# A change to a kernel

A Trainium2 kernel in raw Bass. Each change is traced through the code before it is run; then its result is given, and at the end why.

## The inputs

From the reference program:

~~~python
D_MODEL = 2048
BATCH = 1
SEQ = 256
DEPTH = 1
N_MEM = 256
N_MIXERS = 2
EXPAND = 2
INNER = EXPAND * D_MODEL
XA_HEADS = 4
XA_WIDTH = INNER // 4
XA_DIM = XA_WIDTH // XA_HEADS
MIX_WIDTH = INNER - XA_WIDTH
DN_HEAD_DIM = 128
DN_V_HEADS = MIX_WIDTH // DN_HEAD_DIM
DN_QK_HEADS = DN_V_HEADS // 2
DN_QK_WIDTH = DN_QK_HEADS * DN_HEAD_DIM
DN_CONV = 4
DN_CHUNK = 64
DN_MIX_COLS = 2 * DN_QK_WIDTH + MIX_WIDTH + 2 * DN_V_HEADS
DN_PROJ = DN_MIX_COLS + XA_WIDTH + INNER
SB_HEAD_DIM = 128
SB_HEADS = MIX_WIDTH // SB_HEAD_DIM
SB_BLOCK = 128
SB_MIX_COLS = 3 * MIX_WIDTH
SB_PROJ = SB_MIX_COLS + XA_WIDTH + INNER
EPS = 1e-6
D_MIX = D_MODEL
D_POOL = D_MIX // 2
POOL_WINDOWS = (2, 4, 8, 16)
N_POOL_GROUPS = len(POOL_WINDOWS)
POOL_GROUP = D_POOL // N_POOL_GROUPS
D_ATTN = D_MIX - D_POOL
N_HEADS = 8
HEAD_DIM = D_ATTN // N_HEADS
IDX_HEADS = 16
IDX_DIM = 64
INDEXER_SCALE = (IDX_HEADS * IDX_DIM) ** -0.5
MAX_TOPK = 256
Q_BLOCK = 128
N_BUCKETS = 32
MAX_DISTANCE = 128
def setup_inputs(seed=0):
    out = dict(first_inputs(seed))
    for name, value in second_inputs(seed + 1).items():
        if name != "x":
            out[name + "_2"] = value
    return out
def setup_inputs(seed=0):
    import zlib
    import numpy as np
    out = dict(_drawn_inputs(seed))
    spreads = {}
    factors = {'mem_norm_g': 8.0,
     'xa_q_norm_g': 8.0,
     'xa_k_norm_g': 8.0,
     'dn_out_norm_g': 3.756,
     'ln2_b_2': 2.79}
    for name, (base, spread) in spreads.items():
        noise = np.random.default_rng([zlib.crc32(name.encode()), seed]).standard_normal(out[name].shape)
        drawn = base * np.exp(spread * noise) if base else spread * noise
        out[name] = __import__('jax').numpy.asarray(drawn.astype(out[name].dtype))
    for name, factor in factors.items():
        out[name] = (out[name] * factor).astype(out[name].dtype)
    return out
~~~

## The kernel

This version passes the check below. Parts that the changes do not touch are left out, as marked.

~~~python
import math
from contextlib import ExitStack
from itertools import chain
import numpy as np
import concourse.bass as bass
from concourse import mybir
F = mybir.dt.float32
R = mybir.dt.float32r
U32 = mybir.dt.uint32
ALU = mybir.AluOpType
ACT = mybir.ActivationFunctionType
AX = mybir.AxisListType
# ... lines 13 to 16 left out
ND, NS = 192, 64
# ... lines 18 to 33 left out
VEC = {}
# ... lines 35 to 40 left out
def constants():
# ... lines 42 to 62 left out
    inv = np.stack([1.0 / np.minimum(np.arange(256) + 1, w) for w in (2, 4, 8, 16)]).astype(np.float32)
    inv = np.ascontiguousarray(np.broadcast_to(inv.reshape(1, 1024), (128, 1024)))
    dist = np.maximum(255 - np.arange(384), 0)
    d = np.maximum(dist, 1).astype(np.float32)
    large = 16 + (np.log(d / np.float32(16)) / np.float32(math.log(8.0)) * np.float32(16)).astype(np.int32)
    bucket = np.where(dist < 16, dist, np.minimum(large, 31))
    hot = (np.arange(32)[:, None] == bucket[None, :]).astype(np.float32)
    return c, inv, hot
KV, AB_, XQ_, QK_, VZ, WO, KIWI, QI_, KQ, V2, PU, WO2, WQ, PEER = (
    0, 16, 17, 25, 49, 105, 137, 138, 146, 162, 170, 178, 194, 210)
NUNIT = 466
WIDE = 276
# ... lines 75 to 80 stand in the diff
    return sum(slot(m) == slot(n) for m in range(n + 1))
FILLED = [16 * fills(n) for n in range(NUNIT)]
def before(n):
    return n - NRAW if n < WIDE else None if n == WIDE else n - NRAW - 1
def split(q):
    return q + 1 - min(max(q + 1 - 2 * PEER, 0), 128)
# ... lines 87 to 102 left out
CHUNKS = [list(range(4)), list(range(4, 8)), [10, 12, 14, 16], [18, 20, 22, 24], [26, 28, 30], [11, 13, 15, 17],
          [19, 21, 23, 25], [27, 29, 31], [8, 9]]
AT_CHUNK = [c for c, zs in enumerate(CHUNKS) for _ in zs]
# ... lines 106 to 114 left out
    def wait_ge(self, sem, n):
        if self.passed.get(sem.name, 0) < n:
            self.passed[sem.name] = n
            self.e.wait_ge(sem, n)
# ... lines 119 to 124 left out
def drain(g):
    for _ in g:
        pass
def together(a, b, k=1):
    for _ in a:
        for _ in range(k):
            next(b, None)
    drain(b)
class Plan:
    def __init__(self, steps):
        self.steps = steps
    def do(self, name, *at):
        if name in self.steps:
            self.steps[name](*at)
    def unit(self, n, per=12, later=None):
        for h in range(2):
            if later is None:
                self.do("prep", 2 * n + h)
            else:
                later.append(2 * n + h)
            for part in range(24 // per):
                self.do("mm", n, h, part, per)
                yield
# ... lines 148 to 155 left out
    def units(self, first, count, out):
        for i in range(count):
            yield from self.unit(first + i)
            self.do(out, i)
# ... lines 160 to 284 left out
        for _ in range(WAITS[0]):
# ... lines 286 to 291 left out
        for _ in range(WAITS[1]):
# ... lines 293 to 304 left out
        for _ in range(WAITS[2]):
            yield
        self.do("dn_yss", g)
        for _ in range(WAITS[3]):
# ... lines 309 to 321 left out
        for _ in self.qk_norm(st):
# ... lines 323 to 460 left out
    def peer(self, half, st):
# ... lines 462 to 511 left out
        else:
            drain(st["sparse"])
    def run(self):
        do = self.do
# ... lines 516 to 518 left out
        drain(self.units(AB_, 1, "ab_out"))
        together(self.small_gates(), self.units(XQ_, 8, "xq_out"), 4)
        together(self.cross(), self.units(QK_, 24, "qk_out"), 3)
        self.mix()
# ... lines 523 to 534 stand in the diff
                    for p in range(2):
                        do("index", 2 * i - 2 + part, p)
                elif part < 2:
                    do(("bias", "ki_turn")[part])
            if i < 8:
                do("qi_out", i)
            else:
                do("kq_out", 0)
        for i in range(16):
            if i:
                drain(self.unit(KQ + i))
# ... lines 546 to 559 left out
        drain(stats)
# ... lines 561 to 570 left out
        drain(self.pair(WQ))
        do("qe_out", 0)
        do("qe_out", 1)
        for i in range(2, 16):
# ... lines 575 to 582 left out
            if i == 4:
                drain(ho)
# ... lines 585 to 588 left out
def gate_counts():
    order = []
    Plan({"gate": order.append}).mix()
    return [max(order.index(i) for i in zs) + 1 for zs in CHUNKS]
GATED = gate_counts()
CHAINS = {
# ... lines 595 to 604 stand in the diff
                  ("mask", 2), ("ln1_var", 1), ("ln1_rs", 1)),
    "small_act": (("sg_act", 7), ("rn_root", 1), ("ln1_mu", 1), ("ln1_sd", 1)),
    "scores": (("ca_score", 8), ("aw", 16)), "scores_turned": (("ca_turn", 8), ("at", 16)),
# ... lines 608 to 625 left out
    def at(self, name, n):
        return self[name], n + (SEM_OF[name][1] if name in SEM_OF else 0)
def build(nc, D, out, scratch):
    ctx = ExitStack()
    with ctx:
        def sb(name, shape, dt):
            return ctx.enter_context(nc.sbuf_tensor(name, shape, dt))
        S = Sems(nc, ctx)
        at = S.at
# ... lines 635 to 638 left out
        WH = sb("WH", [128, 4, 1024], R)
        WL = sb("WL", [128, 4, 1024], R)
        PS = ctx.enter_context(nc.psum_tensor("PS", [128, 8, 512], F))
# ... lines 642 to 656 left out
        def f(kb, n):
            return view(kb, n, F)
# ... lines 659 to 663 left out
        def vc(name, i=0, n=1):
            o, _ = VEC[name]
# ... lines 666 to 675 left out
        def tile(ap, i, n=1):
            return ap[:, i * 256:(i + n) * 256]
        def quarter(ap, c):
            return ap[:, c * 1024:c * 1024 + 1024]
        def tok(p):
            return slice(p * 128, p * 128 + 128)
        def blk(ap, i):
            return ap[:, i * 128:i * 128 + 128]
# ... lines 684 to 687 left out
        def done(n):
            return 2 * n + 2
        units = [D["w_kv"][i] for i in range(16)] + [D["w_ab"][0]] + [D["w_xq"][i] for i in range(8)]
# ... lines 691 to 700 left out
        HH, HL, MH, ML = r(0, 4096), r(16, 4096), r(32, 4096), r(48, 4096)
# ... lines 702 to 759 left out
        NI = 96
# ... lines 761 to 812 left out
        Y_SRC = []
        o = 0
        for zs in CHUNKS:
            src = f(80, 2048) if zs[0] < 8 else f(130, 512) if zs[0] == 8 else KT if zs[0] % 2 else QT
            k0 = zs[0] if zs[0] < 8 else 0 if zs[0] == 8 else (zs[0] - 10) // 2
            Y_SRC.append((tile(src, k0, len(zs)), tile(YH, o, len(zs)), tile(YL, o, len(zs))))
# ... lines 819 to 824 stand in the diff
        MX8 = f(25.5, 8)
        SC, WK, MM = f(26, 512), f(28, 512), f(30, 512)
# ... lines 827 to 832 left out
        hank = bass.AP(scratch["bias"].tensor, scratch["bias"].offset, [[1, 128], [384, 8], [1, 256]])
# ... lines 834 to 900 left out
        def sync_program(e):
# ... lines 902 to 944 left out
            def end():
                for p in range(2):
                    s.wait_ge(*at("out_t", 2 * p + 2))
                    e.dma_start(out[0, tok(p), 1024:2048], OUT[p][:, 1024:2048]).then_inc(S["st_sync"], 16)
# ... lines 949 to 955 left out
        def tensor_program(e):
            p = Lane(e)
            def mm(o, l, x, start, stop):
                return e.matmul(o, l, x, start=start, stop=stop)
            def tr(o, i):
                return e.transpose(o, i, C("ident"))
# ... lines 962 to 973 left out
            def feed(n):
                hx, mx, yx = (k3(HH), k3(HL)), (k3(MH), k3(ML)), (Y3, W3)
                x1, x2, h2 = (k3(X1H), k3(X1L)), (k3(XH2), k3(XL2)), (k3(H2H), k3(H2L))
# ... lines 977 to 989 left out
                if n < QK_:
                    i = n - XQ_
                    p.wait_ge(*at("n_lo", 32))
# ... lines 993 to 1004 left out
                if n < WO:
# ... lines 1006 to 1008 left out
                    else:
                        kind, k = FILLS[i - 2]
                        if kind == "v":
                            p.wait_ge(*at("conv", v_index(k) + 1))
                        else:
# ... lines 1014 to 1033 stand in the diff
                        p.wait_ge(*at("qi", i - 1))
                    return *x1, i % 2, True, True
                if n < V2:
# ... lines 1037 to 1041 left out
                    return *x1, i % 2, True, True
# ... lines 1043 to 1056 left out
                if n < WQ:
                    i = n - WO2
                    p.wait_ge(*at("att_lo", 8))
                    if i < 2:
                        p.wait_ge(*at("pu", 7 + i))
                    else:
                        p.wait_ge(*at("r1", i - 1))
                    return *x2, i % 2, True, True
                if n < PEER:
                    i = n - WQ
                    if i < 2:
                        p.wait_ge(*at("r1", 15 + i))
# ... lines 1069 to 1076 left out
                elif half == 0:
                    p.wait_ge(*gelu_of(j - 3))
                elif j < 3:
                    p.wait_ge(*at("acc_a" if j else "acc_v", (1, 1, 4)[j]))
                else:
                    p.wait_ge(*at("u_sum", j - 2))
                return None, None, U_BANK[j % 3], True, True
# ... lines 1084 to 1093 stand in the diff
                    else:
                        p.wait_ge(*at("att_lo", x - 7))
                elif n in (WQ, WQ + 1):
                    p.wait_ge(*at("h2_lo", x // 2 + 1))
            now = {}
            def unit_mm(n, h, part, per):
                if h == 0 and part == 0:
# ... lines 1101 to 1106 stand in the diff
                    wl = WL[:, k, kt * 128:kt * 128 + 128]
                    arrived(n, x)
                    if plain(n):
                        p.wait_ge(*landed(n))
                        t = mm(PS[:, bank, 0:ND], raw_of(n)[:, x * 128:x * 128 + 128], HF[:, x * 256:x * 256 + ND],
                               x == 0, x == 15)
                        continue
                    p.wait_ge(*at("lo", split(2 * n + h)))
# ... lines 1115 to 1126 left out
                if kt == 7 and (n not in SECOND or h == 1):
                    t.then_inc(S["used"], 2 if n in SECOND else 1)
            def warm(count):
                p.wait_ge(*at("pm_lo", 8))
                for _ in range(count):
                    mm(PS[:, 7, :], XH2[:, 0:128], XH2[:, 0:512], True, True)
            def first_warm(count):
                p.wait_ge(*at("n_hi", 2))
                for _ in range(count):
                    mm(PS[:, 7, 0:256], MH[:, 0:128], MH[:, 0:256], True, True)
            def hn_sum(which):
                p.wait_ge(*at("hn_square", HN_N[which]))
                p.wait_ge(*at("n_lo", 32))
# ... lines 1140 to 1156 left out
            def mv_turn(i):
# ... lines 1158 to 1163 left out
                tr(PS[:, 4 + b, 128:256], MVT[b][:, 128:256]).then_inc(S["mv_turn"], 1)
            def sg_turn():
                p.wait_ge(*at("ab", 1))
                p.wait_ge(*at("n_lo", 32))
                tr(PS[:, 2, 0:128], AB[:, 0:128])
                tr(PS[:, 2, 128:256], AB[:, 128:256]).then_inc(S["sg_turn"], 1)
# ... lines 1170 to 1206 left out
            def rn_sum(i):
                unit = 2 * i + 1 if i < 12 else 2 * (i - 12)
# ... lines 1209 to 1261 left out
            def dn_uc(g):
# ... lines 1263 to 1291 left out
            def dn_o(g, n):
                _, bB, bC = dn_bank(g)
# ... lines 1294 to 1314 left out
                if n < 3:
                    for h in range(2):
                        i = 2 * h + t
                        m = mm(blk(PS[:, bB, :], h), blk(dn(g, "kdc"), i), blk(u, h), True, True)
                    mark(g, f"s{n}", m)
            def dn_yss(g):
                bA = dn_bank(g)[0]
                need_g(g, "ysq")
                for i in range(4):
                    m = add_up(bA, i, blk(dn(g, "kb"), i))
                mark(g, "yss", m)
            def dn_ybc(g):
                bB = dn_bank(g)[1]
                need_v(g, "yrc")
# ... lines 1329 to 1334 stand in the diff
                mm(PS[0:8, 2, 0:384], RB, HOT, True, True).then_inc(S["bias_mm"], 1)
            def ki_turn():
                p.wait_ge(*at("ki", 1))
                p.wait_ge(*at("bias_v", 1))
                tr(PS[:, 2, 0:128], T1[:, 0:128])
                tr(PS[:, 2, 128:256], T1[:, 128:256]).then_inc(S["wi_turn"], 1)
            def index(hh, t):
# ... lines 1342 to 1350 left out
                mm(PS[:, 2 + it % 6, 0:n], tile(QI, hh // 2)[:, tok(t)], KI[hh % 2][:, 0:n], True,
                   True).then_inc(S["index"], 1)
            def v2_turn(i):
# ... lines 1354 to 1359 left out
                tr(PS[:, 6 + b, 128:256], V2T[b][:, 128:256]).then_inc(S["v2_turn"], 1)
# ... lines 1361 to 1379 left out
            def av(h):
# ... lines 1381 to 1383 left out
                if h >= 2:
                    p.wait_ge(*at("att_lo", h - 1))
# ... lines 1386 to 1389 left out
            def pm(g, d):
# ... lines 1391 to 1393 left out
                for c in range(2):
                    p.wait_ge(*at("pool", POOL.index(2 * g + c) + 1))
                if g == 3:
                    p.wait_ge(*at("aw_sum", 15 + d))
                elif g == 2:
                    p.wait_ge(*at("att_lo", 7 + d))
                elif g == 1:
                    p.wait_ge(*at("apt", 15 + d))
                else:
                    p.wait_ge(*at("pm_lo", 1 + d))
# ... lines 1404 to 1445 left out
            def s_turn(n, which):
# ... lines 1447 to 1450 left out
                tr(PS[:, 2, which * 128:which * 128 + 128], SEL).then_inc(S["s_turn"], 1)
            def s_gate(n):
                p.wait_ge(*at("s_gate", n + 1))
                p.wait_ge(*at("s_out", 3 * n + 2))
                tr(PS[:, 2, 256:384], SEL).then_inc(S["s_turn"], 1)
# ... lines 1456 to 1488 left out
            def vm(half, j, n, h):
# ... lines 1490 to 1492 left out
                p.wait_ge(*at("lo", split(2 * n + h)))
                ch, cl, _ = ct_of(c)
                start, stop = j == 0, j == 63
                for d in range(2):
                    wh, wl = WH[:, k, d * 512:d * 512 + 512], WL[:, k, d * 512:d * 512 + 512]
# ... lines 1498 to 1502 left out
                for d in range(2):
                    wh, wl = WH[:, k, d * 512:d * 512 + 512], WL[:, k, d * 512:d * 512 + 512]
                    o = PS[:, 2 * h + d, :]
                    mm(o, ch[:, 0:128], wh, start, False)
                    mm(o, ch[:, 0:128], wl, False, False)
                    m = mm(o, cl[:, 0:128], wh, False, stop)
                m.then_inc(S["used"], 1)
# ... lines 1510 to 1512 left out
                    mm(PS[0:64, 4 + d, :], C("fold"), ACC[:, 2048 + d * 512:2560 + d * 512], True, True).then_inc(S["folded"], 1)
            Plan({"n_sum": n_sum, "mm": unit_mm, "warm": warm, "first_warm": first_warm, "hn_sum": hn_sum, "hn_spread": hn_spread,
# ... lines 1515 to 1521 stand in the diff
        def vector_program(e):
            v = Lane(e, S["dve_own"])
# ... lines 1524 to 1528 left out
            def lo_part(q):
                n, h = divmod(q, 2)
                k = (n % 2) * 2 + h
                v.wait_ge(*at("hi", split(q)))
                tt(WL[:, k, :], raw_of(n)[:, h * 1024:h * 1024 + 1024], WH[:, k, :].bitcast(F),
                   ALU.subtract).then_inc(S["lo"], 1)
# ... lines 1535 to 1541 left out
            def m_split(kt):
                v.wait_ge(*at("n_hi", kt + 1))
                stt(tile(ML, kt), tile(MT, kt), vc("mem_g", kt), tile(MH, kt).bitcast(F), ALU.mult,
                    ALU.subtract).then_inc(S["n_lo"], 1)
# ... lines 1546 to 1576 left out
            def n_split(kt):
                v.wait_ge(*at("n_hi", kt + 17))
                stt(tile(HL, kt), tile(TMP, kt), vc("norm_g", kt), tile(HH, kt).bitcast(F), ALU.mult,
                    ALU.subtract).then_inc(S["n_lo"], 1)
            def mk_out(i):
                v.wait_ge(*at("used", done(KV + i)))
# ... lines 1583 to 1585 left out
            def mv_out(i):
                v.wait_ge(*at("used", done(KV + 8 + i)))
# ... lines 1588 to 1691 left out
            def iv_product(c):
                v.wait_ge(*at("iv_product", c + 1))
                for h in range(2):
                    rows = slice(64 * h, 64 * h + 64)
# ... lines 1696 to 1727 left out
            def iv_step(j):
                c, r = slice(0, j + 1), slice(j + 1, 32)
                n = 31 - j
                shape = [NI, 2, j + 1, n]
# ... lines 1732 to 1745 left out
            def iv_out():
                v.wait_ge(*at("iv_inverse", 1))
                copy(iv_t, iv_u.rearrange("p s c r -> p s r c")).then_inc(S["iv_done"], 1)
            def dn_decay(g):
# ... lines 1750 to 1755 left out
            def dn_uc(g):
                bA, _, bC = dn_bank(g)
# ... lines 1758 to 1765 left out
            def dn_low(g):
# ... lines 1767 to 1770 left out
            def dn_o(g, n):
# ... lines 1772 to 1785 left out
            def dn_yss(g):
# ... lines 1787 to 1789 left out
                mark(g, "ysc", stt(rr.rearrange("p (h t) -> p h t", h=2),
                                   PS[:, dn_bank(g)[0], 0:4].rearrange("p (h t) -> p h t", h=2), 1.0 / 128, eps, ALU.mult,
                                   ALU.add))
                need_a(g, "yrt")
                mark(g, "yrc", recip(rr, rr))
            def dn_yn(g):
# ... lines 1796 to 1798 left out
            def y_split(c):
                x, yh, yl = Y_SRC[c]
                v.wait_ge(*at("y_hi", c + 1))
                v.wait_ge(*at("used", done(WO - 1)))
# ... lines 1803 to 1814 stand in the diff
            def ki_out(_):
                v.wait_ge(*at("used", done(KIWI)))
                copy(T1, PS[:, 0, 0:256]).then_inc(S["ki"], 1)
                v.wait_ge(*at("ki", 1))
                copy(KI[0][0:64, :], T1[0:64, :]).then_inc(S["ki_copy"], 1)
            def ki_turn():
# ... lines 1821 to 1823 left out
            def index(hh, t):
# ... lines 1825 to 1830 left out
                else:
                    v.wait_ge(*at("score", it))
                    stt(sc, rl, w, sc, ALU.mult, ALU.add).then_inc(S["score"], 1)
            def topk(step):
# ... lines 1835 to 1849 left out
                else:
# ... lines 1851 to 1853 left out
                    tt(m[:, d], m[:, d], C("causal"), ALU.add).then_inc(S["mask"], 1)
# ... lines 1855 to 1858 left out
            def aw(it):
# ... lines 1860 to 1866 left out
                tt(P, PS[:, 2 + t, 0:n], MM[:, t * 256:t * 256 + n], ALU.add).then_inc(S["aw_sum"], 1)
# ... lines 1868 to 1881 left out
            def av(h):
                v.wait_ge(*at("att_hi", h + 1))
                tt(tile(XL2, 8 + h), PS[:, 6 + h % 2, 0:256], tile(XH2, 8 + h).bitcast(F),
                   ALU.subtract).then_inc(S["att_lo"], 1)
# ... lines 1886 to 1892 left out
                stt(tile(X1, m), tile(X1, m), ALPHA, PS[:, m % 2, 0:256], ALU.mult, ALU.add).then_inc(S["r1"], 1)
# ... lines 1894 to 2116 left out
            def u_sum(half, j):
# ... lines 2118 to 2122 left out
                tt(uz_of(j), PS[:, U_BANK[j % 3], 0:ND], ux_of(j), ALU.add).then_inc(S["u_sum"], 1)
            def c_begin(half):
                gated(*late.pop(0))
            def c_split(half, j):
                hi, lo, _ = ct_of(j % 2)
                v.wait_ge(*at("c_hi", 64 * half + j + 1))
                tt(like(half, lo), c_row(half, j), like(half, hi.bitcast(F)), ALU.subtract).then_inc(S["c_lo"], 1)
            def residual(c):
                rows = slice(0, 128) if c < 2 else slice(0, ND - 128)
# ... lines 2132 to 2136 left out
            def v_evac():
                v.wait_ge(*at("used", done(PEER + 127)))
                for i in range(0, 8, 2):
                    copy(ACC[:, i * 512:i * 512 + 512], PS[:, i, :]).then_inc(S["acc_v"], 1)
            def end():
                v.own()
                v.wait_ge(*at("gated", count["gated"]))
                for d in range(4):
                    x = ACC[:, 2048 + d * 512:2560 + d * 512]
                    v.wait_ge(*at("v_last", d // 2 + 1))
                    tt(x, x, PS[:, 4 + d, :], ALU.add).then_inc(S["y2_last"], 1)
                v.wait_ge(*at("used", done(NUNIT - 1)))
                for t in range(2):
                    for d in range(4):
                        x = OUT[t][:, d * 512:d * 512 + 512]
                        if t == 0:
                            tt(x, x, PS[:, d, :], ALU.add).then_inc(S["y2"], 1)
# ... lines 2154 to 2164 left out
                for t in range(2):
                    for c in range(2):
# ... lines 2167 to 2169 left out
                        v.step(stt(x, x, stat(10 + t), LG[:, o], ALU.add, ALU.mult))
                        v.own()
                        stt(x, x, stat(16 + t), LB[:, o], ALU.mult, ALU.add).then_inc(S["out_t"], 1)
            Plan({"prep": prep, "begin": begin, "m_split": m_split, "n_add": n_add, "n_root": n_root, "n_scale": n_scale,
# ... lines 2174 to 2180 stand in the diff
                  "s_hot": s_hot, "s_pick": s_pick, "s_add": s_add, "s_out": s_out, "s_exp": s_exp, "s_gate": s_gate,
                  "s_gout": s_gout, "g_hots": g_hots, "g_apply": g_apply, "u_sum": u_sum, "u_out": u_out, "c_begin": c_begin, "c_split": c_split,
                  "sp_use": sp_use, "sp_gate": sp_gate, "sp_sum": sp_sum,
                  "residual": residual, "v_evac": v_evac, "end": end}).run()
        def scalar_program(e):
            a = Lane(e, S["act_own"])
            def act(o, i, fn, scale=1.0, bias=0.0, acc=None):
                if acc is None:
                    return e.activation(o, i, fn, scale=scale, bias=bias)
                return e.activation(o, i, fn, scale=scale, bias=bias, accum_out=acc)
            def loads():
                e.dma_start(vec[:, :], D["vec"]).then_inc(S["ld_vec"], 16)
            def con_load():
                e.dma_start(con[:, :], D["con"]).then_inc(S["ld_con"], 16)
            def x_loads():
                for c in range(4):
                    e.dma_start(quarter(XT, c), quarter(D["xT"], c)).then_inc(S[f"ld_x{c}"], 16)
            def hi_part(q):
# ... lines 2199 to 2201 left out
                if n >= 2:
                    a.wait_ge(*at("used", q - 3))
                e.copy(WH[:, k, :], raw_of(n)[:, h * 1024:h * 1024 + 1024]).then_inc(S["hi"], 1)
# ... lines 2205 to 2216 left out
            def m_split(kt):
                a.wait_ge(*at("ld_vec", 16))
                a.wait_ge(*at(f"ld_mem{kt // 4}", 16))
                act(tile(MH, kt), tile(MT, kt), ACT.Identity, scale=vc("mem_g", kt)).then_inc(S["n_hi"], 1)
            def n_root(first):
# ... lines 2222 to 2225 left out
                act(N_RT[first], PS[:, N_BANK[first], 0:256], ACT.Sqrt, scale=1.0 / 2048,
                    bias=C("eps6")).then_inc(S["n_root"], 1)
            def n_split(kt):
                a.wait_ge(*at("n_scaled", kt // 4 + 1))
                act(tile(HH, kt), tile(TMP, kt), ACT.Identity, scale=vc("norm_g", kt)).then_inc(S["n_hi"], 1)
            def hn_sum(which):
                a.wait_ge(*at("hn_sum", HN_N[which]))
                act(HN_ST[which], PS[:, 2, 0:8], ACT.Sqrt, scale=1.0 / 256, bias=C("eps6")).then_inc(S["hn_root"], 1)
            def ab_out(_):
                a.wait_ge(*at("used", done(AB_)))
                a.wait_ge(*at("n_lo", 32))
                e.copy(AB, PS[:, 0, 0:256]).then_inc(S["ab"], 1)
            def sg_exp():
# ... lines 2239 to 2244 left out
                act(sm(2), sm(2), ACT.Ln, bias=1.0).then_inc(S["sg_act"], 1)
# ... lines 2246 to 2277 left out
            def z_out(n, i):
                a.wait_ge(*at("used", done(VZ + n)))
# ... lines 2280 to 2285 left out
            def rn_root():
# ... lines 2287 to 2289 left out
                act(RNK, PS[:, 2, 24:48], ACT.Sqrt, bias=C("eps6")).then_inc(S["rn_root"], 1)
# ... lines 2291 to 2310 left out
            def dn_decay(g):
# ... lines 2312 to 2318 left out
            def dn_uc(g):
                need_p(g, "UC")
                for c in range(2):
                    rows, cols = slice(64 * c, 64 * c + 32), slice(64 * c + 32, 64 * c + 64)
# ... lines 2323 to 2338 left out
            def dn_yss(g):
                need_v(g, "ysc")
                mark(g, "yrt", act(dn_s(g)[:, 0:4], dn_s(g)[:, 0:4], ACT.Sqrt))
            def y_split(c):
                x, yh, _ = Y_SRC[c]
# ... lines 2344 to 2352 stand in the diff
            def index(hh, t):
                it, n = 2 * hh + t, 128 * (t + 1)
                a.wait_ge(*at("index", it + 1))
# ... lines 2356 to 2359 left out
            def kq_out(i):
                a.wait_ge(*at("used", done(KQ + i)))
# ... lines 2362 to 2365 left out
            def v2_out(i):
                a.wait_ge(*at("used", done(V2 + i)))
# ... lines 2368 to 2371 left out
            def aw(it):
                P, st = AW_P[it % 2][:, 0:128 * (it % 2 + 1)], AW_ST[it % 2]
                a.wait_ge(*at("aw_max", it + 1))
                act(P, P, ACT.Exp, bias=st[:, 0:1], acc=st[:, 2:3]).then_inc(S["aw_exp"], 1)
            def av(h):
                a.wait_ge(*at("att", h + 1))
                e.copy(tile(XH2, 8 + h), PS[:, 6 + h % 2, 0:256]).then_inc(S["att_hi"], 1)
            def pu_out(i):
                a.wait_ge(*at("used", done(PU + i)))
                a.wait_ge(*at("ld_hk", 16))
                e.copy(tile(PT_, POOL[i]), PS[:, i % 2, 0:256]).then_inc(S["pu"], 1)
            def pm(g, d):
# ... lines 2384 to 2386 left out
                act(tile(XH2, i), PS[:, 2 + i % 6, 0:256], ACT.Identity, scale=vc("pools", i)).then_inc(S["pm_hi"], 1)
            def dev(m):
# ... lines 2389 to 2392 left out
                act(tile(SQ4, m % 4), tile(X1, m), ACT.Square).then_inc(S["dev_sq"], 1)
            def ln1():
# ... lines 2395 to 2397 left out
                act(RS, RS, ACT.Sqrt, bias=C("eps5")).then_inc(S["ln1_sd"], 1)
            def h2(c):
# ... lines 2400 to 2405 left out
                e.copy(tile(H2H, 2 * c, 2), tile(HF, 2 * c, 2)).then_inc(S["h2_hi"], 1)
            def h_out(it):
                t, c = divmod(it, 4)
                a.wait_ge(*at("h_turn", it + 1))
                a.wait_ge(*at("used", done(WQ - 1)))
                e.copy(STG[:, t, c * 512:c * 512 + 512], PS[:, 4 + it % 4, :]).then_inc(S["h_out"], 1)
            def qe_out(i):
                a.wait_ge(*at("used", done(WQ + i)))
                a.wait_ge(*at("h2_lo", 8))
# ... lines 2415 to 2453 left out
            def u_sum(half, j):
                if half == 0:
                    return
                a.wait_ge(*at("used", done(PEER + 128 + j)))
# ... lines 2458 to 2463 left out
            def u_out(half, j, tq):
# ... lines 2465 to 2468 left out
                else:
                    a.wait_ge(*at("used", done(PEER + j)))
# ... lines 2471 to 2481 left out
            def c_split(half, j):
# ... lines 2483 to 2485 left out
                if j >= 2 or half:
                    a.wait_ge(*at("used", done(PEER + 128 * half + 64 + j - 2) if j >= 2 else done(PEER + 126 + j)))
                hi, _, again = ct_of(j % 2)
# ... lines 2489 to 2491 left out
            def v_evac():
                a.wait_ge(*at("used", done(PEER + 127)))
# ... lines 2494 to 2496 left out
            def end():
                for t in range(2):
# ... lines 2499 to 2504 left out
                    a.step(act(HN[:, t * 2048:t * 2048 + 2048], OUT[t], ACT.Square, bias=stat(10 + t), acc=stat(12 + t)))
                a.own()
                act(stat(14, 2), stat(12, 2), ACT.Sqrt, scale=1.0 / 2048, bias=C("eps5")).then_inc(S["y2_sd"], 1)
                for t in range(2):
                    a.wait_ge(*at("out_t", 2 * t + 1))
                    e.dma_start(out[0, tok(t), 0:1024], OUT[t][:, 0:1024]).then_inc(S["st_act"], 16)
            Plan({"loads": loads, "con_load": con_load, "m_split": m_split, "prep": prep,
                  "n_square": n_square, "begin": begin, "n_root": n_root, "n_split": n_split,
                  "hn_sum": hn_sum, "ab_out": ab_out, "sg_exp": sg_exp,
# ... lines 2514 to 2520 stand in the diff
        def gpsimd_program(e):
            g_ = Lane(e, S["pool_own"])
            tt = e.tensor_tensor
            def hn_square(which):
# ... lines 2525 to 2529 left out
                g_.wait_ge(*at("n_lo", 32))
# ... lines 2531 to 2548 left out
            def dn_low(g):
# ... lines 2550 to 2587 left out
            def iv_out():
# ... lines 2589 to 2604 left out
            def gate(i):
# ... lines 2606 to 2609 left out
                else:
                    g_.wait_ge(*at("xa", 8))
                y = tile(VT, i) if i < 24 else tile(XA, i - 24)
# ... lines 2613 to 2619 stand in the diff
                e.dma_start(HOT, D["hot"]).then_inc(S["ld_hot"], 16)
                e.dma_start(RB, D["rb"]).then_inc(S["ld_hot"], 16)
            def bias():
                g_.wait_ge(*at("bias_v", 1))
                e.dma_start(scratch["bias"], BV).then_inc(S["st_bias"], 16)
                g_.wait_ge(*at("st_bias", 16))
                e.dma_start(HK, hank).then_inc(S["ld_hk"], 16)
            def ki_out(_):
                g_.wait_ge(*at("ki", 1))
                e.dma_start(KI[1][64:128, :], T1[0:64, :]).then_inc(S["ld_ki"], 16)
                for h, rows in enumerate((slice(64, 128), slice(0, 64))):
                    for c in range(2):
                        e.tensor_copy(KI[h][rows, 128 * c:128 * c + 128], C("zero")[rows, :]).then_inc(S["ki_zero"], 1)
            def pool_loads():
                g_.wait_ge(*at("v2_turn", 8))
                e.dma_start(INV, D["inv"]).then_inc(S["ld_inv"], 16)
                g_.wait_ge(*at("apt", 16))
                e.dma_start(PW, D["pw"]).then_inc(S["ld_pw"], 16)
            def pu_out(n):
# ... lines 2639 to 2656 left out
                tt(x, src, x, ALU.subtract).then_inc(S["pool"], 1)
            def sub_load():
                g_.wait_ge(*at("used", done(WQ - 1)))
                g_.wait_ge(*at("pm_lo", 8))
                e.dma_start(SUB, D["sub"]).then_inc(S["ld_sub"], 16)
# ... lines 2662 to 2704 left out
            def c_begin(half):
                if half == 0:
                    return
                g_.wait_ge(*at("used", done(PEER + 191)))
                g_.wait_ge(*at("st_h", 16))
                e.dma_start(HN, scratch["h"].rearrange("p a d -> p (a d)")).then_inc(S["ld_hn"], 16)
                e.dma_start(LG, D["ln2g"]).then_inc(S["ld_ln2"], 16)
                e.dma_start(LB, D["ln2b"]).then_inc(S["ld_ln2"], 16)
# ... lines 2713 to 2723 left out
def layout(inputs):
    a = {k: np.asarray(v) for k, v in inputs.items()}
    def tiles(w):
# ... lines 2727 to 2732 stand in the diff
        return g.reshape(-1, 128).T
    w = a["dn_w_in"][0]
    w2 = a["w_in_2"][0]
    vec = np.concatenate([
        cols(a["norm_g"][0]), cols(a["mem_norm_g"]),
        a["dn_conv_w"][0].reshape(4, 48, 128).transpose(2, 1, 0).reshape(128, 192),
        cols(a["ln1_g_2"][0]), cols(a["ln1_b_2"][0]), cols(a["xa_q_norm_g"][0]), cols(a["xa_k_norm_g"][0]),
        cols(a["dn_out_norm_g"][0]), cols(a["pool_scale_2"][0]),
        np.broadcast_to(a["dn_a_log"], (128, 24)), np.broadcast_to(a["dn_dt_bias"], (128, 24))], axis=1)
    con, inv, hot = constants()
# ... lines 2743 to 2753 stand in the diff
        "pw": np.ascontiguousarray(a["pool_w_2"][0].reshape(4, 2, 128, 256).transpose(2, 0, 1, 3)).reshape(128, 2048),
        "w_o2": tiles(a["w_out_2"][0]), "w_q2": tiles(a["peer_wq_2"][0]),
        "sub": np.ascontiguousarray(a["peer_subkeys_2"][0].transpose(2, 0, 1)),
        "pu": np.ascontiguousarray(a["peer_u_2"][0].reshape(128, 128, 16, 128).transpose(1, 3, 2, 0)).reshape(
            128, 128, 2048),
        "pun": np.ascontiguousarray(a["peer_u_2"][0]), "pv": np.ascontiguousarray(a["peer_v_2"][0]),
        "ln2g": np.ascontiguousarray(np.broadcast_to(a["ln2_g_2"], (128, 2048))),
        "ln2b": np.ascontiguousarray(np.broadcast_to(a["ln2_b_2"], (128, 2048))),
    }
def kernel(**inputs):
# ... lines 2764 to 2767 left out
    D = {k: nc.dram_tensor(f"in_{k}", v.shape, mybir.dt.from_np(v.dtype), kind="ExternalInput").ap()
         for k, v in arrays.items()}
    out = nc.dram_tensor("out_0", (1, 256, 2048), F, kind="ExternalOutput").ap()
    scratch = {"bias": nc.dram_tensor("s_bias", (8, 384), F, kind="Internal").ap(),
               "h": nc.dram_tensor("s_h", (128, 2, 2048), F, kind="Internal").ap(),
               "gb": nc.dram_tensor("s_gb", (2, 24, 2, 128), F, kind="Internal").ap(),
               "kk": nc.dram_tensor("s_kk", (24, 2, 64, 64), F, kind="Internal").ap(),
               "iu": nc.dram_tensor("s_iu", (96, 2048), F, kind="Internal").ap(),
               "it": nc.dram_tensor("s_it", (96, 2048), F, kind="Internal").ap(),
               "im": nc.dram_tensor("s_im", (96, 1024), F, kind="Internal").ap(),
               "gates": nc.dram_tensor("s_gates", (128, 4, NQ, 64), F, kind="Internal").ap()}
# ... lines 2779 to 2781 left out
~~~

## The check

Each version is built for the chip and then run in the instruction-level simulator with its race detector on. The run must end, and the outputs must be finite and agree with the reference within bounds. A version can fail by a data race, a semaphore race, a deadlock, NaN or inf, wrong values, a read of memory that it has not written, or a refusal by the build. The simulator fills memory that was never written with NaN and refuses most reads of bytes that still belong to an earlier tile.

## Change 1, to the kernel above

~~~diff
--- before.py
+++ after.py
@@ -75,6 +75,10 @@
 SECOND = (WQ + 1,)
 def plain(n):
     return PEER <= n < PEER + 64
+def block_of(n):
+    if WO <= n < KIWI:
+        return divmod(n - WO, 8)
+    return None
 def slot(n):
     return n % NRAW if n < WIDE else (n - WIDE + NRAW) % (NRAW + 1)
 def fills(n):
@@ -523,12 +527,17 @@
         for c in range(9):
             do("y_split", c)
         do("x_load")
-        for m in range(16):
-            drain(self.unit(WO + 2 * m))
-            drain(self.unit(WO + 2 * m + 1))
-            do("x1_out", m)
+        for c in range(4):
+            for i in range(8):
+                drain(self.unit(WO + 8 * c + i))
+                if c and i == 0:
+                    do("x1_turn", c - 1)
+            do("x1_add", c)
         do("bias_load")
-        drain(self.units(KIWI, 1, "ki_out"))
+        for part, _ in enumerate(self.unit(KIWI)):
+            if part == 1:
+                do("x1_turn", 3)
+        do("ki_out", 0)
         for i in range(9):
             for part, _ in enumerate(self.unit(QI_ + i)):
                 if part < 2 and i:
@@ -595,10 +604,10 @@
     "projected": (("ab", 1), ("xq", 8), ("qi", 8), ("kq", 16), ("v2", 8), ("pu", 8), ("qe", 16)),
     "inverse": (("rn", 1), ("iv_kept", 12), ("iv_gap", 3), ("iv_between", 1), ("iv_inverse", 1), ("iv_done", 1)),
     "stored": (("st_gb", 32), ("st_kk", 32), ("st_im", 32), ("st_bias", 16), ("st_h", 16)),
-    "residual": (("x1", 16), ("r1", 16)),
+    "residual": (("x1", 8), ("r1", 16)),
     "added": (("n_part", 2), ("mean_part", 1), ("stat_part", 10)),
-    "x_high": (("n_hi", 32), ("y_hi", 9), ("x1_hi", 16), ("att_hi", 8), ("pm_hi", 8), ("h2_hi", 8)),
-    "x_low": (("n_lo", 32), ("y_lo", 9), ("x1_lo", 16), ("att_lo", 8), ("pm_lo", 8), ("h2_lo", 8)),
+    "x_high": (("n_hi", 32), ("y_hi", 9), ("x1_hi", 8), ("att_hi", 8), ("pm_hi", 8), ("h2_hi", 8)),
+    "x_low": (("n_lo", 32), ("y_lo", 9), ("x1_lo", 8), ("att_lo", 8), ("pm_lo", 8), ("h2_lo", 8)),
     "small_pe": (("sg_turn", 1), ("sg_sum", 1), ("rn_sum", 1), ("bias_mm", 1), ("wi_turn", 1), ("pm", 8), ("mean", 1),
                  ("stat", 1)),
     "small_dve": (("sg_min", 1), ("sg_g", 1), ("sg_gc", 2), ("keep", 1), ("ki", 1), ("ki_copy", 1), ("bias_v", 1), ("wi", 1),
@@ -819,6 +828,7 @@
             o += len(zs)
         Y3, W3 = k3(YH), k3(YL)
         X1, X1H, X1L = f(32, 4096), r(48, 4096), r(64, 4096)
+        XR = f(120, 4096).rearrange("p (t d) -> p t d", t=2)
         QI, KK, QQ = f(0, 2048), f(9, 2048), f(17, 2048)
         KI = [f(8, 256), f(139, 256)]
         WI = f(25, 32).rearrange("p (a h) -> p a h", a=2)
@@ -1014,20 +1024,18 @@
                             p.wait_ge(*at("z", k + 1))
                     return *hx, i % 2, True, True
                 if n < KIWI:
-                    m, second = divmod(n - WO, 2)
-                    if m < 2:
-                        p.wait_ge(*at("z", 31 + m))
-                    else:
-                        p.wait_ge(*at("x1", m - 1))
-                    o = 16 * second
-                    return Y3[:, o:o + 16, :], W3[:, o:o + 16, :], m % 2, not second, bool(second)
+                    c, i = block_of(n)
+                    p.wait_ge(*at("z", 32))
+                    if c >= 2:
+                        p.wait_ge(*at("x1_add", 2 * c - 2))
+                    return *yx, (2 * (c % 2), 2 * (c % 2) + 1), i == 0, i == 7
                 if n == KIWI:
-                    p.wait_ge(*at("x1_lo", 16))
+                    p.wait_ge(*at("x1_add", 6))
                     return *x1, 0, True, True
                 if n < KQ:
                     i = n - QI_
                     if i < 2:
-                        p.wait_ge(*at("x1", 16))
+                        p.wait_ge(*at("x1", 8))
                         if i == 0:
                             p.wait_ge(*at("ki", 1))
                     else:
@@ -1084,10 +1092,10 @@
             def arrived(n, x):
                 if n == 0:
                     p.wait_ge(*at("n_lo", x + 1))
-                elif n == WO:
+                elif WO <= n < WO + 8:
                     p.wait_ge(*at("y_lo", AT_CHUNK[x] + 1))
-                elif n == WO + 1:
-                    p.wait_ge(*at("y_lo", AT_CHUNK[16 + x] + 1))
+                elif n == KIWI:
+                    p.wait_ge(*at("x1_lo", x // 2 + 1))
                 elif n == WO2:
                     if x < 8:
                         p.wait_ge(*at("pm_lo", 6 - 2 * (x // 2) + x % 2 + 1))
@@ -1101,6 +1109,19 @@
                     now[n % 2] = feed(n)
                 XH, XL, bank, start, stop = now[n % 2]
                 k = (n % 2) * 2 + h
+                if block_of(n) is not None:
+                    x = 4 * block_of(n)[1] + 2 * h + part
+                    wh, wl = (W[:, k, part * 512:part * 512 + 512] for W in (WH, WL))
+                    arrived(n, x)
+                    p.wait_ge(*at("lo", split(2 * n + h)))
+                    for t in range(2):
+                        o = PS[:, bank[t], :]
+                        mm(o, XH[:, x, tok(t)], wh, start and x % 4 == 0, False)
+                        mm(o, XL[:, x, tok(t)], wh, False, False)
+                        last = mm(o, XH[:, x, tok(t)], wl, False, stop and x % 4 == 3)
+                    if part == 1:
+                        last.then_inc(S["used"], 1)
+                    return
                 for kt in range(part * per // 3, (part + 1) * per // 3):
                     x = 8 * h + kt
                     wh = WH[:, k, kt * 128:kt * 128 + 128]
@@ -1329,6 +1350,16 @@
                 for i in range(4):
                     m = turn_column(blk(PS[:, bB, :], i), dn_s(g)[:, i:i + 1])
                 mark(g, "ybc", m)
+            def x1_turn(c):
+                p.wait_ge(*at("x1_add", 2 * c + 2))
+                if c >= 2:
+                    p.wait_ge(*at("x1_hi", 2 * c - 2))
+                for j in range(4):
+                    b, o = 4 + 2 * (c % 2) + j // 2, 256 * (j % 2)
+                    for t in range(2):
+                        m = tr(PS[:, b, o + 128 * t:o + 128 * t + 128], blk(XR[:, t, :], 4 * c + j))
+                    if j % 2:
+                        m.then_inc(S["x1_turn"], 1)
             def bias():
                 p.wait_ge(*at("ld_hot", 32))
                 need_v(10, "yn")
@@ -1515,7 +1546,7 @@
                   "mv_turn": mv_turn, "sg_turn": sg_turn, "sg_sum": sg_sum, "ca_score": ca_score, "ca_turn": ca_turn,
                   "ca_value": ca_value, "rn_sum": rn_sum, "iv_turn": iv_turn,
                   "iv_product": iv_product, "dn_in": dn_in, "dn_uc": dn_uc, "dn_w": dn_w, "dn_u": dn_u_, "dn_o": dn_o,
-                  "dn_yss": dn_yss, "dn_ybc": dn_ybc, "bias": bias, "ki_turn": ki_turn, "index": index,
+                  "dn_yss": dn_yss, "dn_ybc": dn_ybc, "x1_turn": x1_turn, "bias": bias, "ki_turn": ki_turn, "index": index,
                   "v2_turn": v2_turn, "aw": aw, "at": at_, "av": av, "pm": pm, "mean": mean, "stat": stat_,
                   "h_turn": h_turn, "qs_out": qs_out, "s_turn": s_turn, "s_gate": s_gate, "g_mm": g_mm, "u_out": u_out, "c_begin": c_begin, "vm": vm,
                   "end": end}).run()
@@ -1803,12 +1834,19 @@
                 need_v(10, "yn")
                 need_v(11, "yn")
                 tt(yl, x, yh.bitcast(F), ALU.subtract).then_inc(S["y_lo"], 1)
-            def x1_out(m):
-                v.wait_ge(*at("used", done(WO + 2 * m + 1)))
+            def x1_add(c):
+                v.wait_ge(*at("used", done(WO + 8 * c + 7)))
                 v.wait_ge(*at("ld_res", 16))
-                tt(tile(X1, m), PS[:, m % 2, 0:256], tile(X1, m), ALU.add).then_inc(S["x1"], 1)
-                v.wait_ge(*at("x1_hi", m + 1))
-                tt(tile(X1L, m), tile(X1, m), tile(X1H, m).bitcast(F), ALU.subtract).then_inc(S["x1_lo"], 1)
+                for t in range(2):
+                    o = XR[:, t, 512 * c:512 * c + 512]
+                    tt(o, PS[:, 2 * (c % 2) + t, :], o, ALU.add).then_inc(S["x1_add"], 1)
+            def x1_turn(c):
+                for k in range(2):
+                    m = 4 * c + 2 * k
+                    v.wait_ge(*at("x1", 2 * c + k + 1))
+                    v.wait_ge(*at("x1_hi", 2 * c + k + 1))
+                    tt(tile(X1L, m, 2), tile(X1, m, 2), tile(X1H, m, 2).bitcast(F),
+                       ALU.subtract).then_inc(S["x1_lo"], 1)
             def bias():
                 v.wait_ge(*at("bias_mm", 1))
                 copy(BV, PS[0:8, 2, 0:384]).then_inc(S["bias_v"], 1)
@@ -2174,7 +2212,7 @@
                   "n_split": n_split, "mk_out": mk_out, "mv_out": mv_out, "hn_sum": hn_sum, "hn_apply": hn_apply, "mv_turn": mv_turn, "sg_pre": sg_pre, "sg_exp": sg_exp, "sg_sum": sg_sum,
                   "sg_post": sg_post, "ca_score": ca_score, "ca_turn": ca_turn, "qk_out": qk_out, "v_out": v_out,
                   "rn_root": rn_root, "iv_product": iv_product, "iv_decay": iv_decay, "iv_scale": iv_scale,
-                  "iv_step": iv_step, "iv_out": iv_out, "dn_decay": dn_decay, "dn_uc": dn_uc, "dn_low": dn_low, "dn_o": dn_o, "dn_yss": dn_yss, "dn_yn": dn_yn, "y_split": y_split, "x1_out": x1_out,
+                  "iv_step": iv_step, "iv_out": iv_out, "dn_decay": dn_decay, "dn_uc": dn_uc, "dn_low": dn_low, "dn_o": dn_o, "dn_yss": dn_yss, "dn_yn": dn_yn, "y_split": y_split, "x1_add": x1_add, "x1_turn": x1_turn,
                   "bias": bias, "ki_out": ki_out, "ki_turn": ki_turn, "index": index, "topk": topk, "v2_turn": v2_turn, "aw": aw, "an": an,
                   "at": at_, "av": av, "pm": pm, "r1_out": r1_out, "mean_add": mean_add, "mean_out": mean_out, "dev": dev, "stat": stat_, "ln1": ln1, "h2": h2,
                   "key_top": key_top, "s_begin": s_begin, "s_cand": s_cand, "s_best": s_best, "s_place": s_place,
@@ -2344,9 +2382,12 @@
                 a.wait_ge(*at("gate", GATED[c]))
                 a.wait_ge(*at("used", done(WO - 1)))
                 e.copy(yh, x).then_inc(S["y_hi"], 1)
-            def x1_out(m):
-                a.wait_ge(*at("x1", m + 1))
-                e.copy(tile(X1H, m), tile(X1, m)).then_inc(S["x1_hi"], 1)
+            def x1_turn(c):
+                for k in range(2):
+                    m, b = 4 * c + 2 * k, 4 + 2 * (c % 2) + k
+                    a.wait_ge(*at("x1_turn", 2 * c + k + 1))
+                    e.copy(tile(X1, m, 2), PS[:, b, :]).then_inc(S["x1"], 1)
+                    e.copy(tile(X1H, m, 2), PS[:, b, :]).then_inc(S["x1_hi"], 1)
             def qi_out(i):
                 a.wait_ge(*at("used", done(QI_ + i)))
                 e.copy(tile(QI, i), PS[:, i % 2, 0:256]).then_inc(S["qi"], 1)
@@ -2514,7 +2555,7 @@
                   "sg_post": sg_post, "xq_out": xq_out, "ca_score": ca_score, "ca_value": ca_value, "qk_out": qk_out,
                   "v_out": v_out, "z_out": z_out, "rn_root": rn_root, "iv_turn": iv_turn,
                   "iv_exp": iv_exp, "dn_decay": dn_decay, "dn_uc": dn_uc, "dn_w": dn_w, "dn_u": dn_u_, "dn_y": dn_y, "dn_yss": dn_yss,
-                  "y_split": y_split, "x1_out": x1_out, "qi_out": qi_out, "index": index, "kq_out": kq_out,
+                  "y_split": y_split, "x1_turn": x1_turn, "qi_out": qi_out, "index": index, "kq_out": kq_out,
                   "v2_out": v2_out, "aw": aw, "av": av, "pu_out": pu_out, "pm": pm, "dev": dev, "ln1": ln1, "h2": h2,
                   "h_out": h_out, "qe_out": qe_out, "qs_out": qs_out, "s_exp": s_exp, "u_sum": u_sum, "u_out": u_out, "g_hots": g_hots, "g_apply": g_apply,
                   "sp_gate": sp_gate, "c_split": c_split, "v_evac": v_evac, "end": end}).run()
@@ -2613,7 +2654,7 @@
                 tt(z, z, y, ALU.mult).then_inc(S["gate"], 1)
             def x_load():
                 g_.wait_ge(*at("y_lo", 9))
-                e.dma_start(X1, D["xT"]).then_inc(S["ld_res"], 16)
+                e.dma_start(f(120, 4096), D["x"]).then_inc(S["ld_res"], 16)
             def bias_load():
                 g_.wait_ge(*at("y_lo", 9))
                 g_.wait_ge(*at("used", done(KIWI - 1)))
@@ -2727,6 +2768,9 @@
         k, c = w.shape
         return np.ascontiguousarray(w.reshape(k // 2048, 16, 128, c // 128, 128).transpose(3, 0, 2, 1, 4)).reshape(
             (k // 2048) * (c // 128), 128, 2048)
+    def rows(w):
+        n, c = w.shape
+        return np.ascontiguousarray(w.reshape(n // 512, 4, 128, c // 512, 512).transpose(3, 0, 2, 1, 4)).reshape(-1, 128, 2048)
     def turned(x):
         return np.ascontiguousarray(x.T.reshape(16, 128, 256).transpose(1, 0, 2)).reshape(128, 4096)
     def cols(g):
@@ -2743,11 +2787,11 @@
     order = list(range(8)) + list(range(10, 32, 2)) + list(range(11, 32, 2)) + [8, 9]
     return {
         "con": con, "inv": inv, "hot": hot, "vec": np.ascontiguousarray(vec),
-        "xT": turned(a["x"][0]), "memT": turned(a["mem"][0]),
+        "xT": turned(a["x"][0]), "x": np.ascontiguousarray(a["x"][0].reshape(2, 128, 2048).transpose(1, 0, 2)).reshape(128, 4096), "memT": turned(a["mem"][0]),
         "w_kv": tiles(a["mem_w_kv"][0]),
         "w_qkv": tiles(w[:, 0:6144]), "w_ab": tiles(w[:, 6144:6272]), "w_xq": tiles(w[:, 6192:7216]),
         "w_z": tiles(w[:, 7216:11312]),
-        "w_o": tiles(a["w_out"][0].reshape(32, 128, 2048)[order].reshape(4096, 2048)),
+        "w_o": rows(a["w_out"][0].reshape(32, 128, 2048)[order].reshape(4096, 2048)),
         "w2": tiles(w2[:, 0:5120]),
         "w2_kiwi": tiles(np.concatenate([w2[:, 5120:5200], w2[:, 5072:5120]], axis=1)),
         "rb": a["rel_bias_2"],
~~~

### Trace

1. Hunks in order.
- `block_of(n)`: units 105..136 give (c, i) = divmod(n-105, 8).
- `run`: four blocks of eight units. `x1_turn(c-1)` follows the first unit of block c, `x1_add(c)` ends the block, and `x1_turn(3)` sits inside KIWI.
- `CHAINS`: x1, x1_hi and x1_lo become 8.
- `XR = f(120, 4096)`: 16 KiB at 120..136.
- `feed`: pairs of banks (0,1) and (2,3); waits on z, x1_add, x1.
- `arrived`: y_lo for WO..WO+7, x1_lo for KIWI.
- `unit_mm`: new branch with 512-wide matmuls.
- PE `x1_turn`: transposes into banks 4..7.
- DVE `x1_add` and `x1_turn`; ACT `x1_turn`.
- Pool `x_load`: D["x"] into 120..136.
- `layout`: `rows`, "x", "w_o". The rest is the step tables.

2. Weight layout. `rows(w)` on (4096, 2048) reshapes to (8,4,128,4,512), and transpose (3,0,2,1,4) gives (4,8,128,4,512), so 32 units of [128, 2048]. Unit 8c+i holds k-tiles 4i..4i+3 of columns 512c..512c+511. Half h is 1024 wide, hence two k-tiles, chosen by `part*512`. The code takes `x = 4*i + 2*h + part`: i=0 gives 0,1,2,3, i=3 gives 12..15, i=7 gives 28..31. The default `per=12` gives two parts. The `[order]` permutation is kept, matching the order of Y chunks. The layout is consistent.

3. Accumulation flags. Start holds at i==0 with x%4==0, so x=0 only; stop at x=31 only. Each bank carries one group of 512 fp32 columns, exactly one bank, so `first_mm` clears no other open group. Each token half has its own bank. The three products are XH·wh, XL·wh, XH·wl. Operands are R and the output is F, [128 tok, 512]: legal for TensorE.

4. Count of "used". The new branch increments at part 1 of each h, two per unit, and `done(n)=2n+2` still holds. `hi_part` waits `used q-3`, so WH/WL reuse is unchanged: the last matmul of the half carries the increment and PE completes matmuls in order. The early `return` skips the old loop and the old `used` increment behind it.

5. Banks 0..3. Could block 0 overwrite z results? It waits z 32, so both z banks are read. Could block 1 in banks 2,3 hit readers of the mixer? PE has passed y_lo 9 in unit WO+7 (AT_CHUNK[31]+1 = 9); DVE issues y_split after its mixer reads and waits for `y_hi c+1`, which ACT issues after its own. Block 2 (banks 0,1) waits x1_add 2, both halves of block 0. Block 3 (banks 2,3) waits x1_add 4, block 1. KIWI in bank 0 waits x1_add 6, block 2. QI_+1 in bank 1 rests on the same wait. Bias in bank 2 comes after PE passed x1_add 8 inside `x1_turn(3)`. All are ordered.

6. Banks 4..7. Turn 0 uses 4,5; turn 1 uses 6,7; turn 2 uses 4,5 after x1_hi 2; turn 3 uses 6,7 after x1_hi 4. ACT reads each bank twice, x1 first and x1_hi second. Does x1_hi alone cover the first read? The Trainium skill says ScalarE is strict FIFO, and the second read is behind the first on that queue. FIFO issue by itself is not stated as completion. But DVE `x1_turn` waits for x1 2c+k+1 as well. For turn 2, PE has no direct wait for x1 2; however x1_add 6 comes from DVE after DVE `x1_turn(0)` and `x1_turn(1)`, which waited on x1 up to 4. Turn 2 itself waits x1_add 6 on that queue, so the x1 reads of turns 0 and 1 precede it. Turn 3 waits x1_add 8, likewise after turns 1 and 2. This closes by DVE's own waits.

7. Half-bank collision inside a turn. Bank 4 takes j=0,1 for t=0,1; the increment is on the last transpose of j=1. ACT k=0 waits 2c+1, then reads bank 4 while PE writes bank 5. Different banks, so no PSUM_COLLISION. Tile m=4c+2k is in columns 0..255 and m+1 in 256..511, tokens 0..127 then 128..255, which matches `tile(X1, m, 2)`.

8. XR contents. `x` puts token 128t+p at partition p, slab t, which is the add's `XR[:, t, 512c:...]`. `x1_add` waits ld_res 16 and used. PE turn c waits x1_add 2c+2, both slabs, and reads columns 128(4c+j). Rows were all loaded. The transposes take fp32 with ident, as the other `tr` calls do.

9. Deadlock test. Within block c, after its first unit: DVE `x1_turn(c-1)` needs ACT, which needs PE's turn, which needs x1_add 2c, issued earlier on DVE, plus unit WO+8c, whose preps precede the turn on both engines. In KIWI, generator part 1 is the last yield of h=0, so mm x=0..7 run needing x1_lo up to 4: turns 0 and 1 give exactly 4. Then turn 3 runs on every engine before h=1, whose x=8..15 need 5..8. Turn 2 gave 6, turn 3 gives 8. There is no cycle. The body of `prep` is left out; visible `hi_part(q)` and `lo_part(q)` work on their own q.

10. Chains. x1 now counts 2·4 = 8 by ACT; r1 on the same semaphore comes from DVE. DVE waited x1 8 in turn 3 before any r1, so no r1 increment can meet an x1 wait. x1_hi 8 (ACT) sits between y_hi and att_hi, also ACT; x1_lo 8 likewise on DVE. `QI_` waits x1 8, consistent. x1_add and x1_turn are not in the printed chains; the class behind `S[...]` is left out, and names such as ld_x0 are used the same way.

11. Memory of X1, X1H, X1L. They are at 32..80. Formerly X1 was loaded after y_lo 9; now ACT writes it after x1_turn, which follows ld_res, which follows y_lo 9. PE reads X1H/X1L only after x1_lo, which follows x1_hi. Later users of all six tiles come after KIWI.

12. Region 120..136. Chunk 8's source `f(130, 512)` lies there; its readers are y_hi 9 and y_lo 9, and the DMA waits y_lo 9. Where YL lies is left out. PE reads it through all of WO, so an overlap would be fatal. YH and YL are 32 KiB each. Nothing printed puts either over 120..136. KI[1] at 139 is outside. HOT and RB are loaded after used done(KIWI-1), while `x1_add(3)` and turn 3 may still use XR; their address is left out too. HK and T1 are written after KIWI's matmuls, hence after turn 3's reads.

13. Weighing. Layout, flags, banks, counts and queues all close. The riskiest new access is the DMA into 120..136, closed against the printed former tenant by `g_.wait_ge(*at("y_lo", 9))`; the placement of YL, HOT and RB remains unseen. The forecast is a pass.

Verdict before the run: it passes the check (chance of passing: 77 in 100).

### Result

The version passed the check. It also gave the right result on a Trainium2 chip.

## Why change 1 passed

A near version failed with a data race:

~~~text
PsumBankConflict: PSUM bank conflict (core 0): DVE READ(PS) and the earlier Activation READ(PS) both use PSUM bank 4, partitions 0-31, and nothing orders them: the earlier instruction is Activation instruction #629 and engine DVE is only synchronized with Activation instructions through #627.
Prior Instruction I-25830 : ACT TensorCopy out=[dt.float32@m8192_4096_set:[[4096, 128], [1, 512]]] in=[dt.float32@PS_set+2048:[[4096, 128], [1, 512]]]  update:S[residual]++1
[cut]
~~~

From that version to this one:

~~~diff
--- before.py
+++ after.py
@@ -1354,6 +1354,5 @@
                 p.wait_ge(*at("x1_add", 2 * c + 2))
                 if c >= 2:
-                    p.wait_ge(*at("x1", 2 * c - 2))
-                    p.wait_ge(*at("x1_lo", 2 * c - 2))
+                    p.wait_ge(*at("x1_hi", 2 * c - 2))
                 for j in range(4):
                     b, o = 4 + 2 * (c % 2) + j // 2, 256 * (j % 2)
@@ -1845,6 +1844,7 @@
                 for k in range(2):
                     m = 4 * c + 2 * k
+                    v.wait_ge(*at("x1", 2 * c + k + 1))
                     v.wait_ge(*at("x1_hi", 2 * c + k + 1))
-                    tt(tile(X1L, m, 2), PS[:, 4 + 2 * (c % 2) + k, :], tile(X1H, m, 2).bitcast(F),
+                    tt(tile(X1L, m, 2), tile(X1, m, 2), tile(X1H, m, 2).bitcast(F),
                        ALU.subtract).then_inc(S["x1_lo"], 1)
             def bias():
@@ -2387,8 +2387,6 @@
                     m, b = 4 * c + 2 * k, 4 + 2 * (c % 2) + k
                     a.wait_ge(*at("x1_turn", 2 * c + k + 1))
+                    e.copy(tile(X1, m, 2), PS[:, b, :]).then_inc(S["x1"], 1)
                     e.copy(tile(X1H, m, 2), PS[:, b, :]).then_inc(S["x1_hi"], 1)
-                for k in range(2):
-                    m, b = 4 * c + 2 * k, 4 + 2 * (c % 2) + k
-                    e.copy(tile(X1, m, 2), PS[:, b, :]).then_inc(S["x1"], 1)
             def qi_out(i):
                 a.wait_ge(*at("used", done(QI_ + i)))
~~~

The easiest place to break is the new handoff through PSUM banks 4..7. ACT reads each turned bank twice, for `S["x1"]` and then `S["x1_hi"]`, and DVE must form X1L from the same values. DVE takes them from SBUF: `tt(tile(X1L, m, 2), tile(X1, m, 2), tile(X1H, m, 2).bitcast(F),`, after `v.wait_ge(*at("x1", 2 * c + k + 1))` and the `x1_hi` wait. Only ACT then reads those banks here.

The near version read `PS[:, 4 + 2 * (c % 2) + k, :]` on DVE after `x1_hi` alone, while ACT's `x1` copies came after both `x1_hi` copies. The message names Activation #629, a copy from PS+2048, bank 4, updating `S[residual]`, with DVE synchronized only through #627. Likely these are turn 0's x1 copy and its first x1_hi copy, with the second x1_hi copy between them.

The deciding rule is in the message and in the Trainium skill's PSUM page: two engines may not access one bank and quadrant at once, reads against reads included.

PE's reuse of a bank is also ordered: turn 2 waits `x1_add` 6, which DVE issues after its turns 0 and 1 have waited for x1 up to 4. Turn 3 waits `x1_add` 8, after DVE's turn 2 has waited for x1 6.

The trace in hindsight. The forecast was right. Step 6 carried it: the `x1` waits inside DVE's turns order bank reuse, and its counts recompute. The trace never tested DVE against ACT on banks 4..7; step 7 weighed only PE against ACT, so the hazard that the near version met was not named. Step 11 is false in "all six tiles": that step names three, X1, X1H and X1L. Steps 5, 10 and 12 rested in part on left-out lines: the mixer's banks, `S[...]` for `x1_add` and `x1_turn`, and the placement of YL, HOT and RB. The simulator pass shows that no harmful overlap or unordered access was reported there; the chip run gave the right result.

To carry over. When a change makes one engine copy a PSUM bank twice and another engine needs the same values, check that the second engine reads the SBUF copy, or that its read of that bank is ordered against each of the first engine's reads, for example by a wait for the last of them, because two engines' reads of one bank and quadrant also conflict when nothing orders them.
